# A change to a kernel

A Trainium2 kernel in Tile. Each change is traced through the code before it is run; then its result is given, and at the end why.

## The inputs

From the reference program:

~~~python
D_MODEL = 1024
BATCH = 1
SEQ = 256
DEPTH = 2
CTX_LEN = 256
GRID_W = 64
N_MOD = 9
EPS = 1e-6
FFN_RESIDUAL = 0.5
D_FF = 2816
HEAD_DIM = 64
ROPE_PAIRS = HEAD_DIM // 4
ROPE_THETA = 10000.0
BLOCK = 128
A_HEADS = 8
A_KV = 2
WINDOW = 128
B_HEADS = 8
B_KV = 2
C_HEADS = 4
C_HEAD_DIM = 128
C_CONV = 5
MLSTM_CHUNK = 64
F_BIAS_LO = 3.0
F_BIAS_HI = 6.0
A_WIDTH = A_HEADS * HEAD_DIM
A_KV_WIDTH = A_KV * HEAD_DIM
B_WIDTH = B_HEADS * HEAD_DIM
B_KV_WIDTH = B_KV * HEAD_DIM
C_WIDTH = C_HEADS * C_HEAD_DIM
BRANCH_WIDTH = 512
N_BRANCH = 3
IN_SIZES = (A_WIDTH, A_KV_WIDTH, A_KV_WIDTH, B_WIDTH, B_KV_WIDTH, B_KV_WIDTH, C_WIDTH, C_WIDTH, C_WIDTH, C_WIDTH, 4 * C_HEADS, N_BRANCH * D_MODEL)
IN_WIDTH = sum(IN_SIZES)
kernel_name = 'hybrid_diffusion_trunk'
_drawn_inputs = setup_inputs
def setup_inputs(seed: int = 0) -> dict:
    key = jax.random.key(seed)
    ks = jax.random.split(key, 20)
    f32 = jnp.float32
    def nrm(k, shape, scale):
        return jax.random.normal(k, shape, f32) * scale
    L = DEPTH
    i_bias = nrm(ks[15], (L, 2, C_HEADS), 0.1)
    f_bias = jnp.linspace(F_BIAS_LO, F_BIAS_HI, C_HEADS, dtype=f32) + nrm(ks[16], (L, 2, C_HEADS), 0.1)
    return {
        'x': nrm(ks[0], (BATCH, SEQ, D_MODEL), 1.0),
        'c': nrm(ks[1], (BATCH, D_MODEL), 1.0),
        'ctx': nrm(ks[2], (BATCH, CTX_LEN, D_MODEL), 1.0),
        'c_ctx': nrm(ks[3], (D_MODEL,), 1.0),
        'w_ada': nrm(ks[4], (L, D_MODEL, N_MOD * D_MODEL), 0.5 * D_MODEL ** -0.5),
        'b_ada': nrm(ks[5], (L, N_MOD * D_MODEL), 0.01),
        'norm_g': 1.0 + nrm(ks[6], (L, 6, D_MODEL), 0.02),
        'ffn_w_gate': nrm(ks[7], (L, 2, D_MODEL, D_FF), D_MODEL ** -0.5),
        'ffn_w_up': nrm(ks[8], (L, 2, D_MODEL, D_FF), D_MODEL ** -0.5),
        'ffn_w_down': nrm(ks[9], (L, 2, D_FF, D_MODEL), D_FF ** -0.5),
        'w_in': nrm(ks[10], (L, D_MODEL, IN_WIDTH), D_MODEL ** -0.5),
        'attn_sink': nrm(ks[11], (L, A_HEADS), 0.5),
        'qk_norm_g': 1.0 + nrm(ks[12], (L, 2, HEAD_DIM), 0.02),
        'conv_w': nrm(ks[13], (L, C_CONV, 2 * C_WIDTH), C_CONV ** -0.5),
        'conv_b': nrm(ks[14], (L, 2 * C_WIDTH), 0.01),
        'mlstm_gate_b': jnp.stack([i_bias, f_bias], axis=2).reshape(L, 4 * C_HEADS),
        'mlstm_norm_g': 1.0 + nrm(ks[17], (L, C_WIDTH), 0.02),
        'w_branch': nrm(ks[18], (L, N_BRANCH, BRANCH_WIDTH, D_MODEL), BRANCH_WIDTH ** -0.5),
        'w_out': nrm(ks[19], (L, D_MODEL, D_MODEL), D_MODEL ** -0.5),
    }
def setup_inputs(seed=0):
    import zlib
    import numpy as np
    out = dict(_drawn_inputs(seed))
    spreads = {}
    factors = {'norm_g': 3.604,
     'attn_sink': 8.0,
     'qk_norm_g': 8.0,
     'conv_b': 50.845,
     'mlstm_norm_g': 7.449}
    for name, (base, spread) in spreads.items():
        noise = np.random.default_rng([zlib.crc32(name.encode()), seed]).standard_normal(out[name].shape)
        drawn = base * np.exp(spread * noise) if base else spread * noise
        out[name] = __import__('jax').numpy.asarray(drawn.astype(out[name].dtype))
    for name, factor in factors.items():
        out[name] = (out[name] * factor).astype(out[name].dtype)
    return out
~~~

## The kernel

This version passes the check below. Parts that the changes do not touch are left out, as marked.

~~~python
import math
from contextlib import ExitStack
import numpy as np
import concourse.bass as bass
import concourse.tile as tile
from concourse import mybir
from concourse._compat import with_exitstack
F32 = mybir.dt.float32
F32R = mybir.dt.float32r
I32 = mybir.dt.int32
AF = mybir.ActivationFunctionType
ALU = mybir.AluOpType
AX = mybir.AxisListType
P = 128
D = 1024
NK = 8
# ... lines 17 to 23 stand in the diff
M_SCALE = 128.0 ** -0.5
RSQRT_SEED = 1597463007.0
C_QA, C_KA, C_VA, C_QB, C_KB, C_VB, C_QM, C_KM, C_VM, C_OM, C_GM, C_GL = (
    0, 512, 640, 768, 1280, 1408, 1536, 2048, 2560, 3072, 3584, 3600)
FWD_BLK = {2: 0, 3: 1, 0: 2, 1: 3}
BWD_BLK = {3: 0, 2: 1, 1: 2, 0: 3}
SEQ_TB = ({b: t for t, b in FWD_BLK.items()}, {b: t for t, b in BWD_BLK.items()})
# ... lines 31 to 43 stand in the diff
        pool = lambda name, bufs, **kw: ctx.enter_context(tc.tile_pool(name=name, bufs=bufs, **kw))
        self.cp = pool("const", 1)
        self.lp = pool("layer", 1)
        self.sp = pool("slots", N_SLOT)
        self.wp = pool("weights", N_HI)
        self.tp = pool("tmp", 2)
        self.pp = pool("psum", 8, space=bass.MemoryType.PSUM)
# ... lines 51 to 54 left out
    def nm(self, s):
        self.uid += 1
        return f"{s}_{self.uid}"
    def psum(self):
        return self.pp.tile([P, 512], F32, tag="ps", name=self.nm("ps"))
    def slot(self, shape, dt=F32):
        return self.sp.tile(shape, dt, tag="slot", name=self.nm("slot"))
    def t512(self, shape=None, dt=F32):
        return self.tp.tile(shape or [P, 512], dt, tag="t512", name=self.nm("t5"), bufs=7)
    def t1024(self, shape=None):
        return self.tp.tile(shape or [P, 1024], F32, tag="t1024", name=self.nm("t10"), bufs=3)
    def small(self, n=16):
        return self.tp.tile([P, n], F32, tag="small", name=self.nm("sm"), bufs=16)
    def unit_src(self, key):
        a, kind = self.a, key[0]
        if kind == "ada":
            _, l, g, k, pr = key
            c0 = g * 2048 + pr * 1024
            return a["w_ada"][l, k * P:(k + 1) * P, c0:c0 + 1024], (1024,), False
        if kind == "gu":
            _, l, i, f, w = key
            return a["w_gu"][l, i, f, w], (NK, P), True
        if kind == "down":
            _, l, i, n, fs = key
            f0, nf = fs[0], len(fs)
            src = a["w_down"][l, i, f0 * P:(f0 + nf) * P, n * 512:(n + 1) * 512]
            return src.rearrange("(f p) c -> p f c", p=P), (nf, 512), True
        if kind == "tok":
            _, l, name, ks, n = key
            src = a["w_" + name][l, ks[0] * P:(ks[-1] + 1) * P, :]
            return src.rearrange("(k p) c -> p k c", p=P), (len(ks), n), True
        if kind == "fm":
            _, l, j = key
            return a["w_fm"][l, j], (NK, P), True
        if kind == "br":
            _, l, n, jp = key
            return a["w_br"][l, n, jp], (4, 256), True
        if kind == "out":
            _, l, n, ks = key
# ... lines 94 to 96 left out
    def dma_unit(self, key):
        src, shape, split = self.unit_src(key)
        n = int(np.prod(shape))
        raw = self.wp.tile([P, n], F32, tag="raw", name=self.nm("raw"), bufs=N_RAW)
# ... lines 101 to 103 left out
    def cvt_unit(self, st):
        raw, shape, split = st
# ... lines 106 to 108 left out
        hi = self.wp.tile([P, n], F32R, tag="hi", name=self.nm("hi"))
        lo = self.wp.tile([P, n], F32R, tag="lo", name=self.nm("lo"))
# ... lines 111 to 114 left out
    def run_tasks(self, tasks):
        keys = [k for ks, _ in tasks for k in ks]
        raws, ready = {}, {}
        nd = ncv = pos = 0
        for ks, fn in tasks:
            use = pos + len(ks)
            want = min(len(keys), use + LA_CVT)
            while ncv < want:
                while nd <= ncv:
                    raws[nd] = self.dma_unit(keys[nd])
                    nd += 1
                ready[ncv] = self.cvt_unit(raws.pop(ncv))
                ncv += 1
            while nd < min(len(keys), ncv + LA_DMA):
                raws[nd] = self.dma_unit(keys[nd])
                nd += 1
            fn([ready.pop(i) for i in range(pos, use)])
            pos = use
    def split(self, hi, lo, src):
        self.nc.scalar.activation(out=hi, in_=src, func=AF.Copy)
        self.nc.vector.tensor_tensor(out=lo, in0=src, in1=hi.bitcast(F32), op=ALU.subtract)
    def mm3(self, out, lh, ll, rh, rl, start, stop):
        mm = self.nc.tensor.matmul
        mm(out, lh, rh, start=start, stop=False)
        mm(out, lh, rl, start=False, stop=False)
        mm(out, ll, rh, start=False, stop=stop)
    def copy(self, out, in_):
        self.flip ^= 1
        if self.flip:
            self.nc.scalar.activation(out=out, in_=in_, func=AF.Copy)
# ... lines 145 to 161 stand in the diff
        nc, a, cp = self.nc, self.a, self.cp
        def load(name, shape, src):
            t = cp.tile(shape, F32, name=name)
            nc.scalar.dma_start(t, src)
            return t
        self.sc = load("sc", [P, NK, 32], a["cT"])
# ... lines 168 to 174 left out
        self.X = [cp.tile([P, 2, D], F32, name=f"X{s}") for s in range(2)]
        for s, nme in enumerate(("x", "ctx")):
            nc.scalar.dma_start(self.X[s], a[nme].rearrange("(b p) d -> p b d", p=P))
        nc.scalar.activation(out=self.sc, in_=self.sc, func=AF.Silu)
    def load_layer(self, name, shape, src, bufs=1):
# ... lines 180 to 182 left out
    def ada_consts(self, l):
        lp = self.lp
        self.L[l] = dict(
            ngT=self.load_layer("ngT", [P, 6, NK], self.a["ngT"][l], 2),
            modT=lp.tile([P, 18, 4, 2], F32, tag="modT", name=self.nm("modT"), bufs=2),
            A=lp.tile([P, 3, NK, 2], F32, tag="Amod", name=self.nm("Amod"), bufs=2),
            rows={})
    def mixer_consts(self, l):
# ... lines 191 to 196 left out
        self.mgT = load("mgT", [P, 4], a["mgT"][l])
# ... lines 198 to 203 left out
        for w in range(2):
            cg = lp.tile([P, 2, 64], F32, tag=f"cosg{w}", name=self.nm("cosg"))
            sg = lp.tile([P, 2, 64], F32, tag=f"sing{w}", name=self.nm("sing"))
# ... lines 207 to 214 left out
    def ada_tasks(self, l, g):
# ... lines 216 to 218 left out
        st = {}
        out = []
        def mk(k):
            def fn(units):
                if k == 0:
                    if g == 0:
                        self.ada_consts(l)
                    st["ps"] = self.psum()
                ps = st["ps"]
                for j in range(nj):
                    u = units[j // 2]
                    nc.tensor.matmul(ps[32 * j:32 * j + 32, :], self.sc[:, k, :],
                                     u[:, (j % 2) * 512:(j % 2) * 512 + 512],
                                     start=(k == 0), stop=False, skip_group_check=True)
                if k == NK - 1:
                    bt = self.t512([18, 512])
                    nc.scalar.dma_start(bt, self.a["b_ada"][l])
                    for j in range(nj):
                        c = 4 * g + j
                        nc.tensor.matmul(ps[32 * j:32 * j + 32, :], self.ident[:18, c:c + 1].to_broadcast([18, 32]), bt,
                                         start=False, stop=True, skip_group_check=True)
                    self.ada_finish(self.L[l], g, nj, ps)
# ... lines 241 to 244 left out
    def ada_finish(self, M, g, nj, ps):
# ... lines 246 to 249 left out
        if g in (1, 2, 4):
            k = (1, 2, 4).index(g)
            h = 64 * (k % 2)
            if k % 2 == 0:
                M["rows"][k // 2] = self.lp.tile([P, 512], F32, tag=f"grow{k // 2}", name=self.nm("grow"))
            nc.vector.tensor_copy(M["rows"][k // 2][h:h + 64], ps[h:h + 64])
        pt = self.psum()
# ... lines 257 to 259 left out
        nc.vector.tensor_copy(M["modT"][:, 4 * g:4 * g + nj], src)
        for k in range(3):
            cb = 2 * (3 * k + 1)
            if cb // 4 == g:
                A = M["A"][:, k].rearrange("p (c i) s -> p c i s", c=2)
                ng = M["ngT"][:, 2 * k, :].rearrange("p (c i) -> p c i", c=2)
                for s in range(2):
                    nc.vector.scalar_tensor_tensor(out=A[:, :, :, s], in0=M["modT"][:, cb:cb + 2, :, s], scalar=1.0,
                                                   in1=ng, op0=ALU.add, op1=ALU.mult)
    def gate_task(self, l, k, weight, streams):
        nc = self.nc
        def fn(_):
            rows = self.L[l]["rows"][k // 2]
            ngb = self.t1024()
            nc.scalar.dma_start(ngb, self.a["norm_g"][l, 2 * k + 1].partition_broadcast(P))
            G = self.slot([P, 2, D])
            h0 = 64 * (k % 2)
            for s in streams:
                for h in range(2):
                    r = h0 + 32 * h + s
                    ps = self.psum()
                    nc.tensor.matmul(ps, self.ident[h0:h0 + 64, r:r + 1].to_broadcast([64, P]),
                                     rows[h0:h0 + 64, :], start=True, stop=True)
                    nc.vector.scalar_tensor_tensor(out=G[:, s, h * 512:(h + 1) * 512], in0=ps, scalar=weight,
                                                   in1=ngb[:, h * 512:(h + 1) * 512], op0=ALU.mult, op1=ALU.mult)
                self.Gt[s] = G[:, s, :]
        return [([], fn)]
    def prenorm(self, l, k, s, st):
        nc = self.nc
        M = self.L[l]
        if "hi" not in st:
            st["hi"] = [self.slot([P, 4, T], F32R) for _ in range(2)]
            st["lo"] = [self.slot([P, 4, T], F32R) for _ in range(2)]
        ss = self.small()
        X = self.X[s]
        for b in range(2):
            junk = self.t1024()
            nc.scalar.activation(out=junk, in_=X[:, b, :], func=AF.Square, accum_out=ss[:, b:b + 1])
        r = self.rsqrt(ss[:, :2], 2, 1.0 / D)
        xn = []
        for b in range(2):
            t = self.t1024()
            nc.scalar.activation(out=t, in_=X[:, b, :], func=AF.Copy, scale=r[:, b:b + 1])
            xn.append(t)
        for c2 in range(4):
            pt = self.psum()
            for ci in range(2):
                c = 2 * c2 + ci
                for b in range(2):
                    o = ci * 256 + b * P
                    nc.tensor.transpose(pt[:, o:o + P], xn[b][:, c * P:(c + 1) * P], self.ident)
            h = self.t512()
# ... lines 312 to 320 stand in the diff
            dl = st["lo"][c // 4][:, c % 4:c % 4 + 2, s * 256:s * 256 + 256]
            self.split(dh, dl, hv)
    def post_evac(self, st, ps, tb, n, add):
        nc = self.nc
        if "Y" not in st:
            st["Y"] = {}
        s, b = tb // 2, tb % 2
        if s not in st["Y"]:
            st["Y"][s] = self.slot([P, 2, D])
        y = st["Y"][s][:, b, n * 512:(n + 1) * 512]
        if add:
            nc.vector.tensor_tensor(out=y, in0=ps, in1=y, op=ALU.add)
        else:
            self.copy(y, ps)
    def post_half(self, st, tb, n):
        nc = self.nc
        s, b = tb // 2, tb % 2
        if "ss" not in st:
            st["ss"] = {}
        if s not in st["ss"]:
            st["ss"][s] = self.tp.tile([P, 4], F32, tag="pss", name=self.nm("pss"), bufs=4)
        y = st["Y"][s][:, b, n * 512:(n + 1) * 512]
        junk = self.t512()
        nc.scalar.activation(out=junk, in_=y, func=AF.Square, accum_out=st["ss"][s][:, 2 * n + b:2 * n + b + 1])
        nc.vector.tensor_tensor(out=y, in0=y, in1=self.Gt[s][:, n * 512:(n + 1) * 512], op=ALU.mult)
    def post_finish(self, st, s):
        nc = self.nc
        sq = self.small()
        ss = st["ss"][s]
        nc.vector.tensor_tensor(out=sq[:, :2], in0=ss[:, 0:2], in1=ss[:, 2:4], op=ALU.add)
        r = self.rsqrt(sq[:, :2], 2, 1.0 / D)
# ... lines 352 to 414 stand in the diff
        out = []
# ... lines 416 to 426 stand in the diff
                        self.mm3(ds[tb][:, :n], lh, ll, u[0][:, x, :], u[1][:, x, :], k == 0, k == NK - 1)
                    if gi == ngroups - 1:
# ... lines 429 to 434 stand in the diff
        cb = cos[:, tb, :].unsqueeze(1).to_broadcast([P, nh, 64])
        h3 = lambda x: x.rearrange("p (h d) -> p h d", d=64)
        v.tensor_tensor(out=h3(t), in0=h3(src), in1=cb, op=ALU.mult)
        h5 = lambda x: x.rearrange("p (h x w r) -> p h x w r", x=2, w=2, r=16)
        sq = sin[:, tb, :].rearrange("p (x w r) -> p x w r", x=2, w=2)
        for w in range(2):
            sb = sq[:, :, w, :].unsqueeze(1).to_broadcast([P, nh, 2, 16])
            v.tensor_tensor(out=h5(dst)[:, :, :, w, :], in0=h5(src)[:, :, :, 1 - w, :], in1=sb, op=ALU.mult)
        v.tensor_tensor(out=dst, in0=dst, in1=t, op=ALU.add)
    def headnorm(self, dst, src, nh):
        nc = self.nc
        sq = self.t512()[:, :nh * 64]
        nc.scalar.activation(out=sq, in_=src, func=AF.Square)
        ss = self.small()
        nc.vector.tensor_reduce(out=ss[:, :nh], in_=sq.rearrange("p (h d) -> p h d", d=64), axis=AX.X, op=ALU.add)
        r = self.rsqrt(ss[:, :nh], nh, 1.0 / 64)
        nc.vector.tensor_tensor(out=dst.rearrange("p (h d) -> p h d", d=64), in0=src.rearrange("p (h d) -> p h d", d=64),
                                in1=r.unsqueeze(2).to_broadcast([P, nh, 64]), op=ALU.mult)
    def qk_finish(self, src, nh, tb, branch, w, dst):
        nc = self.nc
        n = nh * 64
        q = self.t512()[:, :n]
# ... lines 457 to 461 left out
        else:
            xn = self.t512()[:, :n]
# ... lines 464 to 466 left out
            else:
                g = self.gqk[:, w, :].unsqueeze(1).to_broadcast([P, nh, 64])
                nc.vector.tensor_tensor(out=q.rearrange("p (h d) -> p h d", d=64),
                                        in0=xn.rearrange("p (h d) -> p h d", d=64), in1=g, op=ALU.mult)
        pt = self.psum()
        nch = n // P
# ... lines 473 to 479 stand in the diff
        qtb = [2 * s + b for s in qs for b in range(2)]
        W = 256 * len(qs)
        out = [([], lambda _: self.mixer_consts(l))]
        R = {}
        def kk(tb, ps):
            if "kT" not in R:
                kv = self.slot([P, 2048])
# ... lines 487 to 490 left out
        def vv(tb, ps):
# ... lines 492 to 495 left out
        def qq(x):
            def f(tb, ps):
                if f"q{x}" not in R:
                    R[f"q{x}"] = self.slot([P, 4, T])
                self.qk_finish(ps, 8, tb, x, 0, R[f"q{x}"][:, :, tb * P:(tb + 1) * P])
            return f
        def vm(tb, ps):
            if "vm" not in R:
                R["vm"] = self.slot([P, 4, 4, 129])
                nc.vector.memset(R["vm"][:, :, :, 128:129], 1.0)
            self.copy(R["vm"][:, tb, :, 0:128], ps.rearrange("p (h d) -> p h d", h=4))
        def om(tb, ps):
# ... lines 508 to 522 stand in the diff
        out += self.tok_tasks(l, "om", 512, 2, qtb, ms, om)
        out += mrg[2]
        out += self.gate_task(l, 1, 1.0, qs)
# ... lines 526 to 536 stand in the diff
                            self.mm3(ds["ps"][tb], lh, ll, u[0][:, x, :], u[1][:, x, :], k == 0, k == NK - 1)
                        if last:
                            self.post_evac(st, ds["ps"][tb], tb, n, False)
                            self.post_half(st, tb, n)
                            if n == 1 and tb % 2 == 1:
# ... lines 542 to 550 stand in the diff
        W = 512 if (need_ctx or c >= 4) else 256
        def fn(units):
            u = units[0]
            if f"cv{c // 4}" not in R:
                R[f"cv{c // 4}"] = self.slot([P, 4, T])
            ps = self.psum()
            for k in range(NK):
                self.mm3(ps[:, :W], u[0][:, k, :], u[1][:, k, :], ms["hi"][k // 4][:, k % 4, :W],
                         ms["lo"][k // 4][:, k % 4, :W], k == 0, k == NK - 1)
            o = R[f"cv{c // 4}"][:, c % 4, :W].rearrange("p (s t) -> p s t", t=256)
            x = ps[:, :W].rearrange("p (s t) -> p s t", t=256)
            nc.vector.tensor_scalar(out=o, in0=x, scalar1=self.convw[:, c, 2:3], scalar2=self.convb[:, c:c + 1],
                                    op0=ALU.mult, op1=ALU.add)
            for d in (-2, -1, 1, 2):
                a, b = max(0, -d), 256 - max(0, d)
                nc.vector.scalar_tensor_tensor(out=o[:, :, a:b], in0=x[:, :, a + d:b + d], scalar=self.convw[:, c, 2 + d:3 + d],
                                               in1=o[:, :, a:b], op0=ALU.mult, op1=ALU.add)
        return ([("fm", l, c)], fn)
    def silu_task(self, R, need_ctx):
        nc = self.nc
        def fn(_):
            for g in range(2):
                W = 512 if (need_ctx or g == 1) else 256
                for h in range(2):
                    t = R[f"cv{g}"][:, 2 * h:2 * h + 2, :W]
                    nc.scalar.activation(out=t, in_=t, func=AF.Silu)
        return [([], fn)]
    def put_y(self, R, n, tb, y):
        nc = self.nc
        if n < 2 and f"y{n}" not in R:
            R[f"y{n}"] = self.slot([P, 4, T])
        if n == 2 and "yh2" not in R:
            R["yh2"] = self.slot([P, 4, T], F32R)
            R["yl2"] = self.slot([P, 4, T], F32R)
        pt = self.psum()
        for c in range(4):
            nc.tensor.transpose(pt[:, c * P:(c + 1) * P], y[:, c * P:(c + 1) * P], self.ident)
        v = pt.rearrange("p (c t) -> p c t", c=4)
        sl = slice(tb * P, (tb + 1) * P)
        if n < 2:
            self.copy(R[f"y{n}"][:, :, sl], v)
        else:
            y = self.t512([P, 4, P])
            nc.vector.tensor_tensor(out=y, in0=v, in1=self.mgT.unsqueeze(2).to_broadcast([P, 4, P]), op=ALU.mult)
            self.split(R["yh2"][:, :, sl], R["yl2"][:, :, sl], y)
    def attn_steps(self, x, qtb, R):
        nc, v = self.nc, self.nc.vector
        items = [(tb, c, s) for tb in qtb for c in range(4) for s in range(2)]
        blk, E, ET = {}, {}, {}
        def score(i):
# ... lines 601 to 606 left out
            B = blk[tb]
# ... lines 608 to 624 left out
        def trans(i):
            tb, c, s = items[i]
            nkb = 4 if tb < 2 else 2
            pt = self.psum()
# ... lines 629 to 633 left out
        def pv(i):
# ... lines 635 to 637 left out
            B = blk[tb]
# ... lines 639 to 660 left out
        def mk(i):
            def fn(_):
                if i < n:
                    score(i)
                if 0 <= i - 2 < n:
                    trans(i - 2)
                if 0 <= i - 3 < n:
                    pv(i - 3)
# ... lines 669 to 672 left out
    def mgate_steps(self, R):
# ... lines 674 to 697 left out
        def rows(_):
# ... lines 699 to 709 left out
            for b in range(4):
                sl = slice(b * P, (b + 1) * P)
# ... lines 712 to 717 left out
            for (i, j) in PAIRS:
# ... lines 719 to 721 left out
                else:
                    v.tensor_scalar(out=o, in0=KR[:, 4 + PAIR_IX[i - 1, j], :], scalar1=b_r[:, i * P - 1:i * P],
                                    scalar2=None, op0=ALU.add)
            R["KR"], R["m_r"] = KR, m_r
        def cols(_):
            KR, m_r = R.pop("KR"), R.pop("m_r")
            ps = self.psum()
# ... lines 729 to 733 left out
            ps2 = self.psum()
            nc.tensor.matmul(ps2[:, :144], self.anti, Z.rearrange("p q r -> p (q r)"), start=True, stop=True)
            ZN = self.lp.tile([P, 18, 8], F32, tag="ZN", name=self.nm("ZN"))
            v.tensor_copy(ZN[:, :, 0:4], Z[:, :, 0:4])
            v.tensor_copy(ZN[:, :, 4:8], ps2[:, :144].rearrange("p (q r) -> p q r", r=8)[:, :, 4:8])
            em = self.lp.tile([P, 4, 8], F32, tag="em", name=self.nm("em"))
            nc.scalar.activation(out=em, in_=ZN[:, 14:18, :], func=AF.Exp, scale=-1.0)
            R["Z"], R["ZN"], R["em"] = Z, ZN, em
        return [([], logsig), ([], rows), ([], cols)]
    def small3(self, shape, tag):
# ... lines 744 to 750 stand in the diff
            return [j for j in (2, 3, 0, 1) if b[j] <= b[tb]]
        def scores(i):
            s, h = items[i]
            C = ctxs[i] = {}
            js = [2, 3, 0, 1] if s == 0 else [2, 3]
            C["js"] = js
            qb = self.psum()
# ... lines 758 to 766 left out
            for n, j in enumerate(js):
                if n % 2 == 0:
                    C["S"].append(self.psum())
                nc.tensor.matmul(C["S"][n // 2][:, (n % 2) * 256:(n % 2) * 256 + 256], R["cv1"][:, h, j * P:(j + 1) * P],
                                 R["cv0"][:, h, s * 256:s * 256 + 256], start=True, stop=True)
            C["W"] = []
            for dr in range(2):
                pairs = [(b, j) for b in range(2) for j in jset(dr, 2 * s + b)]
                Wt = self.t1024([P, len(pairs), P])
                for n, (b, j) in enumerate(pairs):
                    tb = 2 * s + b
                    src = qb[:, dr * 256 + b * P:dr * 256 + b * P + P]
                    if j == tb:
                        v.tensor_tensor(out=Wt[:, n, :], in0=src, in1=self.mask[:, dr, :], op=ALU.add)
                        src = Wt[:, n, :]
                    px = 4 + PAIR_IX[BLK[dr][tb], BLK[dr][j]]
                    nc.scalar.activation(out=Wt[:, n, :], in_=src, func=AF.Exp,
                                         bias=R["ZN"][:, px, 4 * dr + h:4 * dr + h + 1])
                    m = js.index(j)
                    sv = C["S"][m // 2][:, (m % 2) * 256 + b * P:(m % 2) * 256 + b * P + P]
                    v.scalar_tensor_tensor(out=Wt[:, n, :], in0=sv, scalar=M_SCALE, in1=Wt[:, n, :],
                                           op0=ALU.mult, op1=ALU.mult)
                C["W"].append((pairs, Wt))
        def nums(i):
            s, h = items[i]
# ... lines 792 to 799 stand in the diff
                    mine = [(n, j) for n, (bb, j) in enumerate(pairs) if bb == b]
                    for q, (n, j) in enumerate(mine):
                        nc.tensor.matmul(ps[:, dr * 129:dr * 129 + 129], Wt[:, n, :], R["vm"][:, j, h, :],
                                         start=(q == 0), stop=(q == len(mine) - 1))
                r = self.small()
                for dr in range(2):
                    den = ps[:, dr * 129 + 128:dr * 129 + 129]
                    v.scalar_tensor_tensor(out=r[:, dr:dr + 1], in0=den, scalar=-1.0,
                                           in1=R["em"][:, BLK[dr][tb], 4 * dr + h:4 * dr + h + 1],
# ... lines 809 to 815 stand in the diff
        def mk(i):
            def fn(_):
                if i < n:
                    scores(i)
                if i >= 1:
                    nums(i - 1)
            return ([], fn)
# ... lines 823 to 839 stand in the diff
        st = {}
        def mk(j):
            def fn(units):
                if n < 2 and j == 0:
                    y = R.pop(f"y{n}")
                    R[f"yh{n}"] = self.slot([P, 4, T], F32R)
                    R[f"yl{n}"] = self.slot([P, 4, T], F32R)
                    for h in range(2):
                        sl = (slice(None), slice(2 * h, 2 * h + 2), slice(0, W))
                        self.split(R[f"yh{n}"][sl], R[f"yl{n}"][sl], y[sl])
                if n == 0 and j == 0:
                    R["u"] = [self.slot([P, 4, W]) for _ in range(2)]
                if n == 2 and j % 4 == 0:
                    R.setdefault("uhi", []).append(self.slot([P, 4, W], F32R))
                    R.setdefault("ulo", []).append(self.slot([P, 4, W], F32R))
                gu = units[0]
                if j % 2 == 0:
                    st["br"] = units[1]
                bu = st["br"]
                pg = self.psum()
                for k in range(NK):
                    self.mm3(pg[:, :W], gu[0][:, k, :], gu[1][:, k, :], ms["hi"][k // 4][:, k % 4, :W],
                             ms["lo"][k // 4][:, k % 4, :W], k == 0, k == NK - 1)
                pz = self.psum()
                c0 = (j % 2) * P
                for k in range(4):
                    self.mm3(pz[:, :W], bu[0][:, k, c0:c0 + P], bu[1][:, k, c0:c0 + P], R[f"yh{n}"][:, k, :W],
                             R[f"yl{n}"][:, k, :W], k == 0, k == 3)
                g = self.t512()[:, :W]
                nc.scalar.activation(out=g, in_=pg[:, :W], func=AF.Sigmoid)
                u = R["u"][j // 4][:, j % 4, :]
                if n == 0:
                    v.tensor_tensor(out=u, in0=pz[:, :W], in1=g, op=ALU.mult)
                else:
                    v.tensor_tensor(out=g, in0=pz[:, :W], in1=g, op=ALU.mult)
                    v.tensor_tensor(out=u, in0=u, in1=g, op=ALU.add)
                if n == 2:
                    self.split(R["uhi"][j // 4][:, j % 4, :], R["ulo"][j // 4][:, j % 4, :], u)
            keys = [("fm", l, 8 + 8 * n + j)]
            if j % 2 == 0:
                keys.append(("br", l, n, j // 2))
            return (keys, fn)
        return [mk(j) for j in range(8)]
def weave(a, b, head=0, tail=0):
    n = len(a) - head - tail
    out, q = list(a[:head]), 0
    for i, t in enumerate(a[head:head + n]):
        out.append(t)
        want = (i + 1) * len(b) // n
        out += b[q:want]
        q = want
    return out + a[head + n:]
@with_exitstack
def kernel_body(ctx: ExitStack, tc: tile.TileContext, a: dict, out: bass.AP):
    B = Builder(ctx, tc, a)
    nc = tc.nc
    subs = []
    for l in range(2):
# ... lines 898 to 926 stand in the diff
    f = {k: np.asarray(v) for k, v in inp.items()}
    c = np.ascontiguousarray
    a = {}
    a["x"] = c(f["x"].reshape(256, D))
    a["ctx"] = c(f["ctx"].reshape(256, D))
    cT = np.zeros((P, NK, 32), np.float32)
    cT[:, :, 0] = f["c"].reshape(NK, P).T
    cT[:, :, 1] = f["c_ctx"].reshape(NK, P).T
# ... lines 935 to 938 left out
    a["ngT"] = c(f["norm_g"].reshape(2, 6, NK, P).transpose(0, 3, 1, 2))
    gu = np.stack([f["ffn_w_gate"], f["ffn_w_up"]], axis=2)
    a["w_gu"] = c(gu.reshape(2, 2, 2, NK, P, NF, P).transpose(0, 1, 5, 2, 4, 3, 6))
# ... lines 942 to 947 left out
    a["w_kk"] = c(np.concatenate([w[:, :, C_KA:C_KA + 128], w[:, :, C_KB:C_KB + 128]], axis=2))
# ... lines 949 to 991 left out
~~~

## The check

Each version is built for the chip and then run in the instruction-level simulator with its race detector on. The run must end, and the outputs must be finite and agree with the reference within bounds. A version can fail by a data race, a semaphore race, a deadlock, NaN or inf, wrong values, a read of memory that it has not written, or a refusal by the build. The simulator fills memory that was never written with NaN and refuses most reads of bytes that still belong to an earlier tile. Tile gives a tile its slot at its first write; tiles of one tag take their slots in the order in which the code first writes them, while other ready work may be reordered; a deadlock over slots is found when the kernel is built.

## Change 1, to the kernel above

~~~diff
--- before.py
+++ after.py
@@ -17,7 +17,7 @@
 T = 512
 DFF = 2816
 NF = 22
-HF = 11
+FF_PARTS = (8, 7, 7)
 EPS = 1e-6
 NEG = -1.0e30
 ATT_SCALE = 0.125
@@ -31,13 +31,12 @@
 BLK = (FWD_BLK, BWD_BLK)
 PAIRS = [(i, j) for i in range(4) for j in range(i + 1)]
 PAIR_IX = {p: n for n, p in enumerate(PAIRS)}
-N_SLOT = 12
+N_SLOT = 11
 SLOT = 2064
 N_RAW = 4
-N_HI = 4
+N_HI = 5
 LA_DMA = 3
 LA_CVT = 2
-N_EARLY = 4
 class Builder:
     def __init__(self, ctx, tc, a):
         self.tc, self.nc, self.a = tc, tc.nc, a
@@ -145,17 +144,22 @@
         else:
             self.nc.vector.tensor_copy(out, in_)
     def rsqrt(self, ss, n, scale):
-        v, nc = self.nc.vector, self.nc
-        x, y, t = self.small(), self.small(), self.small()
-        x, y, t = x[:, :n], y[:, :n], t[:, :n]
+        v = self.nc.vector
+        x, y, t = (self.small()[:, :n] for _ in range(3))
         v.tensor_scalar(out=x, in0=ss, scalar1=scale, scalar2=EPS, op0=ALU.mult, op1=ALU.add)
         v.tensor_scalar(out=y.bitcast(I32), in0=x.bitcast(I32), scalar1=1, scalar2=None,
                         op0=ALU.logical_shift_right)
+        v.tensor_scalar(out=x, in0=x, scalar1=-0.5, scalar2=None, op0=ALU.mult)
         v.tensor_scalar(out=y.bitcast(I32), in0=y.bitcast(I32), scalar1=-1.0, scalar2=RSQRT_SEED,
                         op0=ALU.mult, op1=ALU.add)
-        for _ in range(4):
-            v.tensor_tensor(out=t, in0=y, in1=y, op=ALU.mult)
-            v.scalar_tensor_tensor(out=t, in0=t, scalar=-0.5, in1=x, op0=ALU.mult, op1=ALU.mult)
+        for _ in range(3):
+            if n <= 2:
+                for i in range(n):
+                    c = slice(i, i + 1)
+                    v.scalar_tensor_tensor(out=t[:, c], in0=y[:, c], scalar=x[:, c], in1=y[:, c], op0=ALU.mult, op1=ALU.mult)
+            else:
+                v.tensor_tensor(out=t, in0=y, in1=y, op=ALU.mult)
+                v.tensor_tensor(out=t, in0=t, in1=x, op=ALU.mult)
             v.scalar_tensor_tensor(out=y, in0=t, scalar=1.5, in1=y, op0=ALU.add, op1=ALU.mult)
         return y
     def consts(self):
@@ -312,9 +316,12 @@
             for ci in range(2):
                 c = 2 * c2 + ci
                 cb, i = 2 * 3 * k + c // 4, c % 4
-                nc.vector.tensor_scalar(out=h[:, ci * 256:ci * 256 + 256], in0=pt[:, ci * 256:ci * 256 + 256],
-                                        scalar1=M["A"][:, k, c, s:s + 1], scalar2=M["modT"][:, cb, i, s:s + 1],
-                                        op0=ALU.mult, op1=ALU.add)
+                o, p = h[:, ci * 256:ci * 256 + 256], pt[:, ci * 256:ci * 256 + 256]
+                sc, sh = M["A"][:, k, c, s:s + 1], M["modT"][:, cb, i, s:s + 1]
+                if ci == 0:
+                    nc.vector.tensor_scalar(out=o, in0=p, scalar1=sc, scalar2=sh, op0=ALU.mult, op1=ALU.add)
+                else:
+                    nc.scalar.activation(out=o, in_=p, func=AF.Identity, scale=sc, bias=sh)
             hv = h.rearrange("p (c t) -> p c t", c=2)
             c = 2 * c2
             dh = st["hi"][c // 4][:, c % 4:c % 4 + 2, s * 256:s * 256 + 256]
@@ -352,63 +359,85 @@
         for b in range(2):
             nc.vector.scalar_tensor_tensor(out=self.X[s][:, b, :], in0=st["Y"][s][:, b, :], scalar=r[:, b:b + 1],
                                            in1=self.X[s][:, b, :], op0=ALU.mult, op1=ALU.add)
-    def ffn_tasks(self, l, i, k, streams, st, done):
+    def ffn_tasks(self, l, i, k, streams, st, pre, done):
         nc = self.nc
         W = 256 * len(streams)
         tbs = [2 * s + b for s in streams for b in range(2)]
         out = []
-        for half in range(2):
+        f0 = 0
+        for part, nf in enumerate(FF_PARTS):
             hs = {}
-            def gu(f, w, half=half, hs=hs):
-                cols = [(0, W)]
-                if half == 0 and 2 * f + w < N_EARLY:
-                    cols = [(256 * s, 256 * s + 256) for s in streams]
+            final = part == len(FF_PARTS) - 1
+            def open_hidden(hs):
+                if "hi" not in hs:
+                    hs["hi"] = [self.slot([P, 4, W], F32R) for _ in range(2)]
+                    hs["lo"] = [self.slot([P, 4, W], F32R) for _ in range(2)]
+            def mms(ps, u, a, b):
+                for kk in range(NK):
+                    hh, hl = st["hi"][kk // 4][:, kk % 4, a:b], st["lo"][kk // 4][:, kk % 4, a:b]
+                    self.mm3(ps[:, a:b], u[0][:, kk, :], u[1][:, kk, :], hh, hl, kk == 0, kk == NK - 1)
+            def act(hs, f, w, ps):
+                if w == 0:
+                    hs["sg"] = self.t512()
+                    nc.scalar.activation(out=hs["sg"][:, :W], in_=ps[:, :W], func=AF.Silu)
+                    return
+                hid = hs.pop("sg")
+                nc.vector.tensor_tensor(out=hid[:, :W], in0=ps[:, :W], in1=hid[:, :W], op=ALU.mult)
+                self.split(hs["hi"][f // 4][:, f % 4, :], hs["lo"][f // 4][:, f % 4, :], hid[:, :W])
+            def gu(f, w, hs=hs):
                 def fn(units):
-                    if "hi" not in hs:
-                        hs["hi"] = [self.slot([P, 4, W], F32R) for _ in range(3)]
-                        hs["lo"] = [self.slot([P, 4, W], F32R) for _ in range(3)]
-                    u = units[0]
+                    open_hidden(hs)
                     ps = self.psum()
-                    for a, b in cols:
-                        for kk in range(NK):
-                            hh, hl = st["hi"][kk // 4][:, kk % 4, a:b], st["lo"][kk // 4][:, kk % 4, a:b]
-                            self.mm3(ps[:, a:b], u[0][:, kk, :], u[1][:, kk, :], hh, hl, kk == 0, kk == NK - 1)
-                    if w == 0:
-                        hs["sg"] = self.t512()
-                        nc.scalar.activation(out=hs["sg"][:, :W], in_=ps[:, :W], func=AF.Silu)
-                        return
-                    hid = hs.pop("sg")
-                    nc.vector.tensor_tensor(out=hid[:, :W], in0=ps[:, :W], in1=hid[:, :W], op=ALU.mult)
-                    self.split(hs["hi"][f // 4][:, f % 4, :], hs["lo"][f // 4][:, f % 4, :], hid[:, :W])
+                    mms(ps, units[0], 0, W)
+                    act(hs, f, w, ps)
                 return fn
-            for f in range(HF):
-                out += [([("gu", l, i, half * HF + f, w)], gu(f, w)) for w in range(2)]
-            if half == 1:
+            def early(units, hs=hs):
+                open_hidden(hs)
+                pss = [self.psum() for _ in units]
+                for s in streams:
+                    if s:
+                        pre(s)
+                    for n, u in enumerate(units):
+                        mms(pss[n], u, 256 * s, 256 * s + 256)
+                for n in range(len(units)):
+                    act(hs, n // 2, n % 2, pss[n])
+            first = 0
+            if part == 0 and len(streams) > 1:
+                first = 2
+                out.append(([("gu", l, i, f, w) for f in range(first) for w in range(2)], early))
+            for f in range(first, nf):
+                out += [([("gu", l, i, f0 + f, w)], gu(f, w)) for w in range(2)]
+            if final:
                 out += self.gate_task(l, k, 0.5, streams)
-            groups = [((0, 1),), ((2, 3),), ((4, 5),), ((6, 7), (8, 9), (10,))]
+            groups = [tuple(range(x, min(x + 2, nf))) for x in range(0, nf, 2)]
+            groups = [tuple(groups)] if final else [(g,) for g in groups]
             for n in range(2):
                 ds = {}
-                def down(gs, last, half=half, n=n, hs=hs, ds=ds):
+                def down(gs, first, last, part=part, nf=nf, n=n, hs=hs, ds=ds, final=final):
                     def fn(units):
-                        if "ps" not in ds:
+                        if first:
                             ds["ps"] = {tb: self.psum() for tb in tbs}
                         for tb in tbs:
                             o = (tb - tbs[0]) * P
                             for u, fs in zip(units, gs):
                                 for x, f in enumerate(fs):
                                     lh, ll = hs["hi"][f // 4][:, f % 4, o:o + P], hs["lo"][f // 4][:, f % 4, o:o + P]
-                                    self.mm3(ds["ps"][tb], lh, ll, u[0][:, x, :], u[1][:, x, :], f == 0, f == HF - 1)
+                                    self.mm3(ds["ps"][tb], lh, ll, u[0][:, x, :], u[1][:, x, :], f == 0, f == nf - 1)
                             if last:
-                                self.post_evac(st, ds["ps"][tb], tb, n, half == 1)
-                                if half == 1:
+                                self.post_evac(st, ds["ps"][tb], tb, n, part > 0)
+                                if final:
                                     self.post_half(st, tb, n)
                                     if n == 1 and tb % 2 == 1:
                                         self.post_finish(st, tb // 2)
                                         done(tb // 2)
                     return fn
-                for gs in groups:
-                    keys = [("down", l, i, n, tuple(half * HF + f for f in fs)) for fs in gs]
-                    out.append((keys, down(gs, gs == groups[-1])))
+                gsn = groups
+                if final and n == 0:
+                    gsn = [(g,) for g in groups[0]]
+                for gs in gsn:
+                    keys = [("down", l, i, n, tuple(f0 + f for f in fs)) for fs in gs]
+                    out.append((keys, down(gs, gs == gsn[0], gs == gsn[-1])))
+            f0 += nf
         return out
     def tok_tasks(self, l, name, n, kper, tbs, ms, evac):
         ds = {}
@@ -416,11 +445,11 @@
         ngroups = NK // kper
         def mk(gi):
             ks = tuple(range(gi * kper, (gi + 1) * kper))
-            def fn(units):
+            def fn(units, only=None):
                 u = units[0]
-                if gi == 0:
-                    ds.update({tb: self.psum() for tb in tbs})
-                for tb in tbs:
+                for tb in only or tbs:
+                    if gi == 0:
+                        ds[tb] = self.psum()
                     for x, k in enumerate(ks):
                         lh = ms["hi"][k // 4][:, k % 4, tb * P:(tb + 1) * P]
                         ll = ms["lo"][k // 4][:, k % 4, tb * P:(tb + 1) * P]
@@ -429,6 +458,14 @@
                         evac(tb, ds[tb][:, :n])
             return ([("tok", l, name, ks, n)], fn)
         return [mk(g) for g in range(ngroups)]
+    def by_stream(self, tasks, pre):
+        def fn(units):
+            for s in range(2):
+                if s:
+                    pre(s)
+                for u, (_, t) in zip(units, tasks):
+                    t([u], [2 * s, 2 * s + 1])
+        return [([k for ks, _ in tasks for k in ks], fn)]
     def rope(self, dst, src, nh, tb, cos, sin):
         v = self.nc.vector
         t = self.t512()[:, :nh * 64]
@@ -473,7 +510,7 @@
         for c in range(nch):
             nc.tensor.transpose(pt[:, c * P:(c + 1) * P], q[:, c * P:(c + 1) * P], self.ident)
         self.copy(dst, pt[:, :n].rearrange("p (c t) -> p c t", c=nch))
-    def mixer_tasks(self, l, need_ctx, ms, done):
+    def mixer_tasks(self, l, need_ctx, ms, pre, done):
         nc = self.nc
         st = {}
         qs = [0, 1] if need_ctx else [0]
@@ -508,15 +545,15 @@
             g = self.t512()
             nc.scalar.activation(out=g, in_=ps, func=AF.Sigmoid)
             self.mlstm_readout(R, tb, g)
-        out += self.tok_tasks(l, "kk", 256, 4, range(4), ms, kk)
-        out += self.tok_tasks(l, "vvg", 272, 4, range(4), ms, vv)
-        out += self.tok_tasks(l, "vm", 512, 2, range(4), ms, vm)
+        out += self.by_stream(self.tok_tasks(l, "kk", 256, 4, range(4), ms, kk), pre)
+        out += self.tok_tasks(l, "vvg", 272, 2, range(4), ms, vv)
         out += weave(self.tok_tasks(l, "qa", 512, 2, qtb, ms, qq(0)), self.mgate_steps(R))
         out += self.tok_tasks(l, "qb", 512, 2, qtb, ms, qq(1))
         conv = [self.conv_task(l, c, ms, R, need_ctx) for c in range(8)]
         mrg = [self.merge_tasks(l, n, ms, R, qs) for n in range(3)]
         out += self.attn_steps(0, qtb, R)
         out += weave(mrg[0], self.attn_steps(1, qtb, R))
+        out += self.tok_tasks(l, "vm", 512, 2, range(4), ms, vm)
         out += conv
         out += self.silu_task(R, need_ctx)
         out += weave(mrg[1], self.mlstm_steps(R, qs))
@@ -526,11 +563,11 @@
         for n in range(2):
             ds = {}
             def wout(ks, last, n=n, ds=ds):
-                def fn(units):
+                def fn(units, only=None):
                     u = units[0]
                     if "ps" not in ds:
                         ds["ps"] = {tb: self.psum() for tb in qtb}
-                    for tb in qtb:
+                    for tb in only or qtb:
                         for x, k in enumerate(ks):
                             lh = R["uhi"][k // 4][:, k % 4, tb * P:(tb + 1) * P]
                             ll = R["ulo"][k // 4][:, k % 4, tb * P:(tb + 1) * P]
@@ -542,9 +579,17 @@
                                 self.post_finish(st, tb // 2)
                                 done(tb // 2)
                 return fn
+            tasks = []
             for g in range(4):
                 ks = (2 * g, 2 * g + 1)
-                out.append(([("out", l, n, ks)], wout(ks, g == 3)))
+                tasks.append(([("out", l, n, ks)], wout(ks, g == 3)))
+            if n == 1:
+                def tail(units, tasks=tasks):
+                    for tb in qtb:
+                        for u, (_, t) in zip(units, tasks):
+                            t([u], [tb])
+                tasks = [([k for ks, _ in tasks for k in ks], tail)]
+            out += tasks
         return out
     def conv_task(self, l, c, ms, R, need_ctx):
         nc = self.nc
@@ -744,7 +789,7 @@
         return self.lp.tile(shape, F32, tag="s3" + tag, name=self.nm("s3"))
     def mlstm_steps(self, R, qs):
         nc, v = self.nc, self.nc.vector
-        items = [(s, h) for s in qs for h in range(4)]
+        items = [(s, h) for h in range(4) for s in qs]
         ctxs = {}
         def jset(dr, tb):
             b = BLK[dr]
@@ -792,8 +837,6 @@
             C = ctxs.pop(i)
             for b in range(2):
                 tb = 2 * s + b
-                if "hm" not in R:
-                    R["hm"] = self.slot([P, 4, 512])
                 ps = self.psum()
                 for dr in range(2):
                     pairs, Wt = C["W"][dr]
@@ -809,7 +852,7 @@
                                            op0=ALU.mult, op1=ALU.max)
                     v.tensor_tensor(out=r[:, dr:dr + 1], in0=den, in1=r[:, dr:dr + 1], op=ALU.max)
                 v.reciprocal(out=r[:, :2], in_=r[:, :2])
-                hm = R["hm"][:, tb, h * P:(h + 1) * P]
+                hm = R["cv0"][:, h, tb * P:(tb + 1) * P]
                 v.tensor_scalar(out=hm, in0=ps[:, 0:P], scalar1=r[:, 0:1], scalar2=None, op0=ALU.mult)
                 v.scalar_tensor_tensor(out=hm, in0=ps[:, 129:129 + P], scalar=r[:, 1:2], in1=hm, op0=ALU.mult, op1=ALU.add)
         n = len(items)
@@ -823,17 +866,17 @@
         return [mk(i) for i in range(n + 1)]
     def mlstm_readout(self, R, tb, gate):
         nc, v = self.nc, self.nc.vector
-        hm = R["hm"][:, tb, :]
-        junk = self.t512()
+        hm = R["cv0"][:, :, tb * P:(tb + 1) * P]
+        junk, y = self.t512([P, 4, P]), self.t512()
         ss = self.small()
         nc.scalar.activation(out=junk, in_=hm, func=AF.Square)
-        v.tensor_reduce(out=ss[:, :4], in_=junk.rearrange("p (h d) -> p h d", h=4), axis=AX.X, op=ALU.add)
+        v.tensor_reduce(out=ss[:, :4], in_=junk, axis=AX.X, op=ALU.add)
         r = self.rsqrt(ss[:, :4], 4, 1.0 / P)
         for h in range(4):
             sl = slice(h * P, (h + 1) * P)
-            v.scalar_tensor_tensor(out=hm[:, sl], in0=hm[:, sl], scalar=r[:, h:h + 1], in1=gate[:, sl],
+            v.scalar_tensor_tensor(out=y[:, sl], in0=hm[:, h, :], scalar=r[:, h:h + 1], in1=gate[:, sl],
                                    op0=ALU.mult, op1=ALU.mult)
-        self.put_y(R, 2, tb, hm)
+        self.put_y(R, 2, tb, y)
     def merge_tasks(self, l, n, ms, R, qs):
         nc, v = self.nc, self.nc.vector
         W = 256 * len(qs)
@@ -898,29 +941,30 @@
         subs += [("ffn", l, 0), ("mix", l, 1), ("ffn", l, 2)]
     streams = lambda n: [0] if n == 5 else [0, 1]
     states = [{} for _ in subs]
+    def pre(n):
+        return lambda s: B.prenorm(subs[n][1], subs[n][2], s, states[n])
     def done(n):
         def go(s):
             if n == 5:
-                if s == 0:
-                    nc.sync.dma_start(out.rearrange("(b p) d -> p b d", p=P), B.X[0])
-            elif s in streams(n + 1):
-                B.prenorm(subs[n + 1][1], subs[n + 1][2], s, states[n + 1])
+                nc.sync.dma_start(out.rearrange("(b p) d -> p b d", p=P), B.X[0])
+            elif s == 0:
+                pre(n + 1)(0)
         return go
     B.consts()
     tasks = B.ada_tasks(0, 0)
-    tasks.append(([], lambda _: [B.prenorm(0, 0, s, states[0]) for s in range(2)]))
+    tasks.append(([], lambda _: pre(0)(0)))
     for n, (kind, l, k) in enumerate(subs):
         if kind == "mix":
-            tasks += B.mixer_tasks(l, l == 0, states[n], done(n))
+            tasks += B.mixer_tasks(l, l == 0, states[n], pre(n), done(n))
             continue
-        sub = B.ffn_tasks(l, k // 2, k, streams(n), states[n], done(n))
+        sub = B.ffn_tasks(l, k // 2, k, streams(n), states[n], pre(n), done(n))
         side = []
         if k == 0:
             for g in range(1, 5):
                 side += B.ada_tasks(l, g)
         elif l == 0:
             side = B.ada_tasks(1, 0)
-        tasks += weave(sub, side, 4, 6)
+        tasks += weave(sub, side, 4, 8)
     B.run_tasks(tasks)
 _OUT_SHAPE = (256, 1024)
 def _layout(inp):
~~~

### Trace

1. The diff, hunk by hunk.
   - Constants: `HF` becomes `FF_PARTS = (8, 7, 7)`, `N_SLOT` goes from 12 to 11, `N_HI` from 4 to 5, and `N_EARLY` goes. Pools `slots` and `weights` change.
   - `rsqrt`: -0.5 is folded into `x`, with three iterations and per-column scalars for n <= 2. Tag `small`.
   - `prenorm`: odd chunks go to a ScalarE `Identity` with pointer scale and bias. PSUM is read, `h` (t512) written.
   - `ffn_tasks`: three parts, an `early` task of four units, and a last down task of four units. Tags `slot`, `ps`, `hi`, `lo`, `t512`.
   - `tok_tasks`, `by_stream`: the `kk` tasks run one stream at a time, with `pre(1)` between streams.
   - `mixer_tasks`: `vvg` uses kper 2, `vm` moves to after the second attention, and the last `wout` becomes `tail`.
   - `mlstm_*`: items are reordered, slot tile `hm` is removed, results go into `cv0`, and the readout writes a t512 tile.
   - `kernel_body`: `done` runs only `pre(n + 1)(0)`, and the weave tail is 8.

2. `rsqrt`. The shift reads `x` before `x` becomes -0.5x. Then t = y·x·y = -0.5·x·y², and y = (t + 1.5)·y, which is Newton's step. `x` and `t` are [P,n] slices, and `x[:, c]` is a [P,1] scalar operand. Three `small` tiles are taken as before. The arithmetic holds.

3. `Identity` in `prenorm`. ScalarE may read PSUM, and scale and bias may be per-partition pointer operands. out = sc·in + sh equals the VectorE form. `A` and `modT` for the next sub-block are written before the read: `weave(sub, side, 4, 8)` leaves a tail of two `gu`, one gate task, four down tasks and one four-unit task, 8 in all. All ada tasks therefore precede the gate task and `done`. Closed.

4. Who writes stream 1 of `st["hi"]`? For FFNs with two streams, `early` calls `pre(s)` for s = 1 before `mms(..., 256, 512)`. For mixers, `by_stream` calls `pre(1)` before the stream-1 `kk`. For n = 5, `streams` is [0], `first` stays 0 and only columns 0:256 are read. X[1] is final when `pre(1)` runs for n = 1 to 4, since `post_finish` for stream 1 ended the previous sub-block; for n = 0 it comes straight from the load in `consts`. Closed.

5. Is `early` short of `hi` slots? `use + LA_CVT` can ask for six units against five slots. The sixth conversion waits for unit 0, freed by stream-1 matmuls that need `pre(1)`. Those instructions need no further `hi` slot, and other ready work may go ahead, so the wait can end. PSUM: four `pss` plus `pt` tiles that are evacuated in turn, within 8.

6. Slots in an FFN, out of 11. State 4, hidden 4 (two hi, two lo, `f // 4` at most 1), `Y` 2, `G` 1: 11. In the last task `done(0)` takes 4 for the next state. The old state's last read is the final `gu`, and stream 0's `Y` is last read in `post_finish`, before `done(0)`, so the count is hidden 4 + Y 1 + G 1 + new 4 = 10. Both fit, the first exactly.

7. Slots in the mixer of layer 0, first half. `ms` holds 4. `kk` takes the `kv` slot, then come `q0` and `q1`, then `y0`: 8. After the first attention `q0` is free. In `weave(mrg[0], attn_steps(1))`, task j = 0 takes `yh0` and `yl0`: ms 4, kv, q1, y0, yh0, yl0 = 9; then `u[0]` = 10. `y0` is released by the splits; `y1` and `u[1]` bring it to 11. It fits because `vm` now comes later; with `vm` it was 12, the old bound. The attention lines that are left out cannot need another held slot there, as the old count was already 12.

8. Second half. After `mrg[0]` and attention 1, kv, q1, yh0 and yl0 are free. Still needed: ms 4 (both later merges multiply by `ms`), `u[0]` and `u[1]` (read by `v.tensor_tensor(out=u, in0=u, in1=g, op=ALU.add)`), and `y1`: 7. `vm` is written: 8. `conv` writes `cv0` and `cv1`: 10. `silu_task` is in place.

9. Next is `weave(mrg[1], self.mlstm_steps(R, qs))`, whose first task is `mrg[1]` with n = 1, j = 0:
   `y = R.pop(f"y{n}")`, two new slot tiles, then `self.split(R[f"yh{n}"][sl], R[f"yl{n}"][sl], y[sl])`.
   The ScalarE copy writes `yh1`: slot 11. The VectorE subtract writes `yl1`: slot 12, while it reads `y1`. `R.pop` only drops a Python name; the tile stays until its last accessor, which is the split itself. So twelve tiles must be live at once: 4 ms, u0, u1, y1, vm, cv0, cv1, yh1, yl1. The pool has 11. With 12 it fitted, and `hm`, written later, took the slot of `y1`. Removing `hm` therefore did not lower this peak.

10. Can another tile be released first, by reordering? `y1` needs the blocked subtract. `ms` is needed by `mrg[2]`, `u` by merge adds that need `pz`, and `cv0` by the readout after that. Left, beside `yh1`, which the blocked subtract also reads, are `cv1` (last read in `scores` of item 7) and `vm` (last read in `nums` of item 7). With 8 merge and 9 mLSTM tasks, `want = (i + 1) * 9 // 8` gives 1 after i = 0, 4 after i = 3, 7 after i = 6 and 9 after i = 7. Steps 7 and 8, which hold those reads, come after merge task j = 7.

11. Could those steps overtake the merges? Their `ps` tiles are first written after those of j = 7. Each merge task opens a `pz` that cannot finish, since `mm3` needs `yl1`, and holds a `g` that waits for `pz`. Even if each `pz` got its first `yh1` matmul, `pz0` to `pz6` hold seven banks and `g0` to `g6` hold all seven `t512` slots. `pg7` takes the eighth bank, and its `Sigmoid` has no `t512` slot. No bank is left for step 7's `qb`. So neither `cv1` nor `vm` is released, and the cycle closes on every schedule.

12. Remaining places. Writing `hm` into `cv0[:, h, tb]` is safe in order: `nums(i - 1)` overwrites the (s, h) block that only `scores(i - 1)` reads as query. `tail` gives each tb its full k = 0..7 chain, and with uhi 2, ulo 2, Y 1, G 1 and the next state's 4 it comes to 10. In `mrg[2]`, `u[0]` is free by j = 4, so ms 4, yh2, yl2, u[1] and four split tiles make 11.

13. Ranking: the one fault found is the slot shortage at `yl1` in layer 0's mixer, certain and independent of schedule. It should surface when Tile allocates slots at build time, before any value is computed. The forecast is a deadlock over the `slot` tag.

Verdict before the run: it deadlocks (chance of passing: 4 in 100).

### Result

The version deadlocked.

~~~text
DeadlockException: Deadlock detected!
Tile mgT_2339_13517 (needed by I-13518, InstDMACopy from kernel.py::185) is waiting for a slot of tag 'mgT' of pool 'layer' (bufs=1); all of that tag's slots are held by mgT_499_3082.
Tile slot_1183_6080 (needed by I-6082, InstTensorTensor from kernel.py::134) is waiting for a slot of tag 'slot' of pool 'slots' (bufs=11); all of that tag's slots are held by slot_1141_5749, slot_1145_5779, slot_1162_5924, slot_1182_6079, slot_469_2935, slot_470_2936, slot_471_2937, slot_472_2938, slot_884_4688, slot_885_4689, slot_962_5012.
Tile ps_1252_6606 (needed by I-6607, InstMatmult from kernel.py::845) is waiting for a slot of tag 'ps' of pool 'psum' (bufs=8); all of that tag's slots are held by ps_1185_6110, ps_1196_6203, ps_1213_6315, ps_1228_6432, ps_1245_6544, ps_1247_6561, ps_1248_6566, ps_1249_6569.
Tile raw_1274_6744 (needed by I-6745, InstDMACopy from kernel.py::101) is waiting for a slot of tag 'raw' of pool 'weights' (bufs=4); all of that tag's slots are held by raw_1226_6405, raw_1242_6515, raw_1243_6517, raw_1258_6634.
Tile hi_1256_6630 (needed by I-6632, InstActivation from kernel.py::110) is waiting for a slot of tag 'hi' of pool 'weights' (bufs=5); all of that tag's slots are held by hi_1172_6027, hi_1192_6172, hi_1224_6401, hi_1238_6507, hi_1240_6511.
Tile t10_1251_6589 (needed by I-6590, InstActivation from kernel.py::828) is waiting for a slot of tag 't1024' of pool 'tmp' (bufs=3); all of that tag's slots are held by t10_1232_6457, t10_1233_6466, t10_1250_6572.
If the tiles on a line above must be live at the same time, raise bufs= for their tag or give some of them another tag.
  line 1032, in kernel: with tile.TileContext(nc) as tc:
~~~

## Trying a fix

Step 9 found it: `slot_1183` is `yl1`, blocked at line 134, the split's subtract. The eleven holders are its `ms`, `u`, `y1` (`slot_962`), `vm`, `cv0`, `cv1` and `yh1` (`slot_1182`). The repair splits `y1` before `vm` takes a slot, keeping `N_SLOT = 11`.

~~~diff
--- before.py
+++ after.py
@@ -554,4 +554,5 @@
         out += self.attn_steps(0, qtb, R)
         out += weave(mrg[0], self.attn_steps(1, qtb, R))
+        out.append(([], lambda _: self.split_y(R, 1, W)))
         out += self.tok_tasks(l, "vm", 512, 2, range(4), ms, vm)
         out += conv
@@ -878,4 +879,11 @@
                                    op0=ALU.mult, op1=ALU.mult)
         self.put_y(R, 2, tb, y)
+    def split_y(self, R, n, W):
+        y = R.pop(f"y{n}")
+        R[f"yh{n}"] = self.slot([P, 4, T], F32R)
+        R[f"yl{n}"] = self.slot([P, 4, T], F32R)
+        for h in range(2):
+            sl = (slice(None), slice(2 * h, 2 * h + 2), slice(0, W))
+            self.split(R[f"yh{n}"][sl], R[f"yl{n}"][sl], y[sl])
     def merge_tasks(self, l, n, ms, R, qs):
         nc, v = self.nc, self.nc.vector
@@ -884,12 +892,6 @@
         def mk(j):
             def fn(units):
-                if n < 2 and j == 0:
-                    y = R.pop(f"y{n}")
-                    R[f"yh{n}"] = self.slot([P, 4, T], F32R)
-                    R[f"yl{n}"] = self.slot([P, 4, T], F32R)
-                    for h in range(2):
-                        sl = (slice(None), slice(2 * h, 2 * h + 2), slice(0, W))
-                        self.split(R[f"yh{n}"][sl], R[f"yl{n}"][sl], y[sl])
                 if n == 0 and j == 0:
+                    self.split_y(R, 0, W)
                     R["u"] = [self.slot([P, 4, W]) for _ in range(2)]
                 if n == 2 and j % 4 == 0:
~~~

At the early split, `ms` 4, `u` 2, `y1`, `yh1` and `yl1` make 9 once the first merge and second attention finish. Releasing `y1` leaves 8; `vm`, `cv0` and `cv1` bring 11, and the woven mLSTM and merge take no more. Layer 1 has the same count. The mixer's end also reaches 11, so the margin is zero; a later fault hidden by this deadlock is the main risk, but passing is likely. Chance of passing: 82 in 100.

The patched version passed the check.

The pass confirms that splitting `y1` before `vm` removes the shortage with `N_SLOT = 11`; the patched version was not run on a chip. It cures the fault for the check and keeps the smaller pool. It gives up the split's place inside the merge, so `yh1` and `yl1` hold two slots through `vm` and `conv`. The match of holders to tiles, `slot_962` as `y1` included, is inferred from numbering and creation order.

## Why change 1 failed

The rule comes from Tile's slots: a tile gets one at its first write, and the slot is freed only after the tile's last access, so a split needs its source and both outputs at once. `R.pop` frees nothing. Before the change the twelfth slot held `yl1`. Removing `hm` did not lower this peak, because `hm` was first written after the split.

On a chip. The build stops while the instructions are being ordered, so no program exists and nothing reaches a chip.

The trace in hindsight. The forecast was right. Step 9 decided it: its eleven tiles and the twelfth, `yl1`, match the message's count and the waiting subtract.

Step 11 is false on where the jam closes: "`pz0` to `pz6` hold seven banks" and "`pg7` takes the eighth bank". The numbering points to five `pz` banks (likely ps_1185, 1196, 1213, 1228 and 1245) and three of `scores` (1247 to 1249), with `nums` waiting for a bank. No t512 shortage is printed. Its conclusion, that `cv1` and `vm` stay held, stands.

Step 7 infers the need of left-out attention lines, and step 12 judges `cv0` with part of `scores` left out. The patched version passes with 11 slots, which settles the doubt over whether the totals in steps 6, 7 and 12 fit.

To carry over. When a change takes one slot from a shared tag because a tile was removed, recount the live tiles at every peak of that tag, and count a split's source together with both of its outputs. The removed tile may not have been live at the highest peak.
